# A change to a kernel

A Trainium2 kernel in raw Bass. Each change is traced through the code before it is run; then its result is given, and at the end why.

## The inputs

From the reference program:

~~~python
D_MODEL = 1024
BATCH = 1
SEQ = 256
DEPTH = 1
CHUNK = 64
PLE_DIM = 256
RMS_EPS = 1e-6
LN_EPS = 1e-5
SGU_HEADS = 8
SGU_HEAD_DIM = 128
SGU_WIDTH = SGU_HEADS * SGU_HEAD_DIM
SGU_LEN = 128
SSM_HEADS = 16
SSM_HEAD_DIM = 64
SSM_INNER = SSM_HEADS * SSM_HEAD_DIM
SSM_GROUPS = 4
SSM_STATE = 128
SSM_CONV = 4
SSD_CHUNK = 128
SSM_CONV_DIM = SSM_INNER + 2 * SSM_GROUPS * SSM_STATE
N_EXPERTS = 32
TOP_K = 4
D_FF_EXPERT = 1024
SWIGLU_LIMIT = 7.0
SWIGLU_ALPHA = 1.702
MOE_BLOCK = 256
OFF_U = 0
OFF_V = OFF_U + SGU_WIDTH
OFF_Z = OFF_V + SGU_WIDTH
OFF_XBC = OFF_Z + SSM_INNER
OFF_DT = OFF_XBC + SSM_CONV_DIM
OFF_GA = OFF_DT + SSM_HEADS
OFF_GB = OFF_GA + D_MODEL
IN_PROJ_DIM = OFF_GB + D_MODEL
kernel_name = "hybrid_sgu_ssd_moe_streaming_block"
_drawn_inputs = setup_inputs
def setup_inputs(seed: int = 0) -> dict:
    key = jax.random.key(seed)
    ks = iter(jax.random.split(key, 40))
    def nrm(shape, scale):
        return jax.random.normal(next(ks), shape, jnp.float32) * scale
    def gain(shape):
        return 1.0 + nrm(shape, 0.05)
    L = DEPTH
    dt0 = jnp.exp(jax.random.uniform(next(ks), (L, SSM_HEADS), jnp.float32)
                  * (math.log(0.1) - math.log(0.001)) + math.log(0.001))
    dt_bias = dt0 + jnp.log(-jnp.expm1(-dt0))
    a_log = jnp.log(jax.random.uniform(next(ks), (L, SSM_HEADS), jnp.float32, 1.0, 16.0))
    return {
        "x": nrm((BATCH, SEQ, D_MODEL), 1.0),
        "p": nrm((L, BATCH, SEQ, PLE_DIM), 1.0),
        "mix_norm": gain((L, D_MODEL)),
        "w_in": nrm((L, D_MODEL, IN_PROJ_DIM), D_MODEL ** -0.5),
        "sgu_ln_g": gain((L, SGU_WIDTH)),
        "sgu_ln_b": nrm((L, SGU_WIDTH), 0.02),
        "sgu_w": nrm((L, SGU_HEADS, SGU_LEN, SGU_LEN), SGU_LEN ** -0.5),
        "sgu_b": 1.0 + nrm((L, SGU_HEADS, SGU_LEN), 0.1),
        "conv_w": nrm((L, SSM_CONV, SSM_CONV_DIM), SSM_CONV ** -0.5),
        "conv_b": nrm((L, SSM_CONV_DIM), 0.02),
        "dt_bias": dt_bias,
        "a_log": a_log,
        "d_skip": 1.0 + nrm((L, SSM_HEADS), 0.1),
        "ssm_norm": gain((L, SSM_INNER)),
        "w_branch_a": nrm((L, SGU_WIDTH, D_MODEL), SGU_WIDTH ** -0.5),
        "w_branch_b": nrm((L, SSM_INNER, D_MODEL), SSM_INNER ** -0.5),
        "w_out": nrm((L, D_MODEL, D_MODEL), D_MODEL ** -0.5),
        "ffn_norm": gain((L, D_MODEL)),
        "w_router": nrm((L, D_MODEL, N_EXPERTS), D_MODEL ** -0.5),
        "b_router": nrm((L, N_EXPERTS), 0.01),
        "w1": nrm((L, N_EXPERTS, D_MODEL, 2 * D_FF_EXPERT), D_MODEL ** -0.5),
        "b1": nrm((L, N_EXPERTS, 2 * D_FF_EXPERT), 0.01),
        "w2": nrm((L, N_EXPERTS, D_FF_EXPERT, D_MODEL), D_FF_EXPERT ** -0.5),
        "b2": nrm((L, N_EXPERTS, D_MODEL), 0.01),
        "ple_norm": gain((L, D_MODEL)),
        "w_ple_gate": nrm((L, D_MODEL, D_MODEL), D_MODEL ** -0.5),
        "w_ple_proj": nrm((L, PLE_DIM, D_MODEL), PLE_DIM ** -0.5),
        "final_norm": gain((D_MODEL,)),
    }
def setup_inputs(seed=0):
    import zlib
    import numpy as np
    out = dict(_drawn_inputs(seed))
    spreads = {}
    factors = {'sgu_ln_b': 3.396, 'b1': 8.0, 'b2': 8.0, 'ple_norm': 7.762}
    for name, (base, spread) in spreads.items():
        noise = np.random.default_rng([zlib.crc32(name.encode()), seed]).standard_normal(out[name].shape)
        drawn = base * np.exp(spread * noise) if base else spread * noise
        out[name] = __import__('jax').numpy.asarray(drawn.astype(out[name].dtype))
    for name, factor in factors.items():
        out[name] = (out[name] * factor).astype(out[name].dtype)
    return out
~~~

## The kernel

This version passes the check below. Parts that the changes do not touch are left out, as marked.

~~~python
from contextlib import ExitStack
import concourse.bass as bass
from concourse import mybir
FP32 = mybir.dt.float32
FP32R = mybir.dt.float32r
I32 = mybir.dt.int32
ALU = mybir.AluOpType
ACT = mybir.ActivationFunctionType
AX = mybir.AxisListType
P = 128
D = 1024
TOKENS = 256
TT = TOKENS // P
KT = D // P
W = 512
HALVES = D // W
CHUNK = 64
SGU_HEADS = 8
HEADS = 16
# ... lines 20 to 26 left out
PLE = 256
E = 32
TOPK = 4
F = 1024
# ... lines 31 to 35 left out
OFF_U, OFF_V, OFF_Z, OFF_XBC = 0, D, 2 * D, 3 * D
OFF_DT = OFF_XBC + CONV_TILES * P
OFF_GA = OFF_DT + HEADS
OFF_GB = OFF_GA + D
SLOTS = 64
OVF = TOKENS * TOPK // SLOTS
RW1, RW2 = 2, 4
W1C, W2C = KT // RW1, KT // RW2
NCH = W1C + W2C
# ... lines 45 to 50 stand in the diff
WEIGHTS = [("xbc", b, j) for b in range(4) for j in range(2)]
WEIGHTS += [(n, b, kh) for n in NATURAL for b in range(2) for kh in range(2)]
HALF_OF = {name: i for i, name in enumerate(WEIGHTS)}
NB = 4
FIRST_WA = HALF_OF["wa", 0, 0]
SPLIT = HALF_OF["pg", 0, 0]
def unit_order():
    two = [(a, b) for a in range(TT) for b in range(2)]
    nat = lambda n: [(n, b, t) for b in range(HALVES) for t in range(TT)]
# ... lines 60 to 70 left out
    u += nat("z")
    u += [("state", h) for h in range(2)]
    u += [("yd", 0, 0), ("yd", 0, 1), ("yd", 1, 0), ("yo", 0), ("yd", 1, 1), ("yo", 1)]
# ... lines 74 to 83 stand in the diff
BANKS = 8
# ... lines 85 to 87 left out
def build(nc, x_in, p_in, mix_norm, w_in, sgu_ln_g, sgu_ln_b, sgu_w, sgu_b, conv_w, conv_b, dt_bias,
# ... lines 89 to 91 left out
    with ctx:
        def sb(name, shape, dt=FP32):
            return ctx.enter_context(nc.sbuf_tensor(name, shape, dt))
        def sem(name):
            return ctx.enter_context(nc.semaphore(name))
        def alias(name, at, shape, dt=FP32R):
# ... lines 98 to 101 left out
        X_AT, HT_AT = 0, TT * D * 4
        BLK_AT = HT_AT + KT * TOKENS * 4
        RING_AT = BLK_AT + NB * HALF * 4
        CHUNK_BYTES = 2 * F * 4
# ... lines 106 to 109 left out
        a_hi = alias("a_hi", X_AT, [P, KT, TOKENS])
        a_lo = alias("a_lo", HT_AT, [P, KT, TOKENS])
        b_hi = alias("b_hi", RING_AT + 6 * CHUNK_BYTES, [P, KT, TOKENS])
        b_lo = alias("b_lo", RING_AT + 7 * CHUNK_BYTES, [P, KT, TOKENS])
# ... lines 114 to 124 left out
        wring = sb("wring", [P, RING, 2 * F])
        xbcT = sb("xbcT", [P, CONV_TILES, TOKENS])
        vz = sb("vz", [P, 2, TT * D])
        u = sb("u", [P, TT, D])
        ga = sb("ga", [P, TT, D])
        gb = sb("gb", [P, TT, D])
# ... lines 131 to 139 left out
        wr = sb("wr", [P, KT, E])
# ... lines 141 to 166 left out
        def chunk(i, a=0, n=2 * F):
            return wring[:, i, a:a + n]
# ... lines 169 to 175 stand in the diff
        cbm = chunk(4, 512, 1024).rearrange("p (c g q) -> p c g q", c=TT, g=GROUPS)
# ... lines 177 to 183 left out
        ln_g, ln_b = chunk(10, 0, D), chunk(10, D, D)
        sgu_nat = chunk(11, 0, D).rearrange("p (g s) -> p g s", g=SGU_HEADS)
# ... lines 186 to 205 stand in the diff
        act_p = g_sb
        actT = xc[:, 2048:2560]
        y_sb = xc[:, 2560:3072]
        sel = xc[:, 3072:3200].rearrange("p (t s) -> p t s", t=TT)
        selg = xc[:, 3200:3456].rearrange("p (t s) -> p t s", t=TT)
        selgT = xc[:, 3456:3712].rearrange("p (t s) -> p t s", t=TT)
# ... lines 212 to 214 left out
        def table(at, n, rows=P):
# ... lines 216 to 219 left out
        gateT = table(832, TOKENS, E)
# ... lines 221 to 231 left out
        ecnt = table(1736, 4, E)
# ... lines 233 to 235 left out
        banks = [ctx.enter_context(nc.psum_tensor(f"bank{i}", [P, W], FP32)) for i in range(BANKS)]
        ACC = [[banks[t * 2 + dh] for dh in range(2)] for t in range(TT)]
        GLU, LIN, YB, TB = banks[4:8]
# ... lines 239 to 247 left out
        row_half_used = sem("row_half_used")
        wdt_high = sem("wdt_high")
        wdt_low = sem("wdt_low")
        act_high = sem("act_high")
# ... lines 252 to 258 left out
        b2_loaded = sem("b2_loaded")
        fnorm_loaded = sem("fnorm_loaded")
        pg_loaded = [sem(f"pg_loaded{i}") for i in range(4)]
        ovf_loaded = [sem(f"ovf_loaded{i}") for i in range(NCH)]
        b1_high = sem("b1_high")
        b1_low = sem("b1_low")
        wpp_loaded = sem("wpp_loaded")
        p_loaded = sem("p_loaded")
# ... lines 267 to 270 left out
        xn_done = sem("xn_done")
# ... lines 272 to 277 stand in the diff
        conv_done = sem("conv_done")
# ... lines 279 to 293 left out
        y_done = sem("y_done")
        yssq_done = sem("yssq_done")
# ... lines 296 to 298 left out
        merged = sem("merged")
# ... lines 300 to 309 left out
        chunk_used = sem("chunk_used")
# ... lines 311 to 320 left out
        y_copied = sem("y_copied")
        selT_filled = sem("selT_filled")
        selT_done = sem("selT_done")
# ... lines 324 to 327 left out
        acc_done = sem("acc_done")
# ... lines 329 to 349 left out
        def bank_of(name):
            return banks[UNIT[name] % BANKS]
        def wait_filled(eng, name):
            i = UNIT[name]
            eng.wait_ge(filled[i % BANKS], i // BANKS + 1)
        def wait_empty(eng, name):
            i = UNIT[name]
            if i >= BANKS:
                eng.wait_ge(drained[i % BANKS], i // BANKS)
        def wait_taken(eng, *names):
            for name in names:
                i = UNIT[name]
                eng.wait_ge(drained[i % BANKS], i // BANKS + 1)
        def all_of(kind):
            return [n for n in UNITS if n[0] == kind]
        def full(name):
            return filled[UNIT[name] % BANKS]
        def empty(name):
            return drained[UNIT[name] % BANKS]
# ... lines 369 to 384 left out
        def seg4(ap):
            return ap.rearrange("p (a b) -> p a b", b=P)
# ... lines 387 to 390 left out
        def _(sp):
# ... lines 392 to 404 left out
            def load(dst, src, done):
                sp.dma_start(dst, src).then_inc(done, 16)
# ... lines 407 to 436 left out
            def load_chunk(g):
                sp.dma_start(slots[g % NSLOT], chunk_src(g // NCH, g % NCH)).then_inc(loaded[g % NSLOT], 16)
            for i in range(NB, SPLIT):
                weights_used(sp, i - NB)
                load_half(i)
                if i == HALF_OF["gb", 0, 0]:
# ... lines 443 to 455 stand in the diff
                    load_chunk(3)
            for t in range(TT):
                load(x[:, t, :], x_in[0, t * P:(t + 1) * P, :], x_reloaded)
            sp.wait_ge(merged, 4)
# ... lines 460 to 462 left out
            wait_filled(sp, ("wo", 0, 1))
            load_chunk(4)
            load_chunk(5)
            sp.wait_ge(b1_low, 2)
            load(b2_all, b2[0], b2_loaded)
            wait_filled(sp, ("wo", 1, 1))
            for g in range(6, NSLOT):
                load_chunk(g)
# ... lines 471 to 488 stand in the diff
            n = sp.value_load(n_extra[0:1, 0:1], min_val=0, max_val=OVF - 1)
            with sp.If(n > 0):
                sp.wait_ge(ovf_dve, 5)
                with sp.Fori(0, n) as q:
                    e = sp.value_load(ids[0:1, bass.ds(q, 1)], min_val=0, max_val=E - 1)
                    for c in range(NCH):
                        sp.wait_ge(chunk_used, NCH * q + (NCH * E + max(0, c - 3)))
                        sp.dma_start(slots[OVF_SLOTS[c]], chunk_src(e, c)).then_inc(ovf_loaded[c], 16)
# ... lines 497 to 503 left out
        def _(pool):
# ... lines 505 to 519 left out
            def subtract(dst, raw, hi, done):
# ... lines 521 to 537 left out
        def _(pe):
            mm = nc.tensor.matmul
            def transposes(name, parts):
                wait_empty(pe, name)
                bank = bank_of(name)
                for i, part in enumerate(parts):
                    k, m = part.shape
                    last = nc.tensor.transpose(bank[0:m, i * P:i * P + k], part, ident[0:k, 0:k])
                last.then_inc(full(name), 1)
            def dense(name, lhsT, rhs):
                wait_empty(pe, name)
                n = len(lhsT)
                for k in range(n):
                    last = mm(bank_of(name)[:, :], lhsT[k], rhs[k], start=(k == 0), stop=(k == n - 1))
                last.then_inc(full(name), 1)
            def three(out, lhs, rhs, start, stop):
# ... lines 554 to 560 stand in the diff
                    for kh in range(2):
# ... lines 562 to 567 stand in the diff
                                last = three(bank_of((kind, b, t))[:, :], (hi[:, k, cols], lo[:, k, cols]),
                                             (high(i)[:, kk * W:(kk + 1) * W], blk_lo[:, i % NB, kk * W:(kk + 1) * W]),
# ... lines 570 to 577 stand in the diff
            pe.wait_ge(mix_loaded, 16)
            for h in range(HALVES):
# ... lines 580 to 611 left out
            for t in range(TT):
                for k in range(KT):
                    cols, heads = slice(t * P, (t + 1) * P), slice(k * HEADS, (k + 1) * HEADS)
# ... lines 615 to 702 left out
            wait_taken(pe, *all_of("yaT"))
            natural("wa", b_hi, b_lo, [0])
            pe.wait_ge(yb_done, 2)
            for t in range(TT):
# ... lines 707 to 728 stand in the diff
            def logits(t, h):
                wait_taken(pe, ("fT", t, h))
                for k in range(4 * h, 4 * h + 4):
# ... lines 732 to 752 stand in the diff
            rank = bank_of(name)
            mm(rank[:, 0:2 * E], strict[:], mask.rearrange("p t e -> p (t e)"), start=True, stop=False, skip_group_check=True)
            mm(rank[:, E:2 * E], ones[:], mask[:, 0, :], start=False, stop=True, skip_group_check=True)
            mm(rank[:, 2 * E:3 * E], ones[:], mask[:, 0, :], start=False, stop=False, skip_group_check=True)
            mm(rank[:, 2 * E:3 * E], ones[:], mask[:, 1, :], start=False, stop=True,
               skip_group_check=True).then_inc(full(name), 1)
# ... lines 759 to 765 left out
            def scatter(wait):
                wait()
                for t in range(TT):
                    for dh in range(2):
                        last = mm(ACC[t][dh][:, :], selgT[dh * SLOTS:(dh + 1) * SLOTS, t, :],
                                  y_sb[dh * SLOTS:(dh + 1) * SLOTS, :], start=False, stop=True, skip_group_check=True)
                return last
# ... lines 773 to 776 left out
            def streamed(j, r, i=0, **kind):
                def arrived(c):
# ... lines 779 to 785 stand in the diff
                    for kk in range(RW1):
# ... lines 787 to 792 left out
                    last.then_inc(chunk_used, 1)
# ... lines 794 to 796 left out
                for g, bank in enumerate((GLU, LIN)):
                    last = mm(bank[:, :], esel[:, :], b1_pair[:, g * W:(g + 1) * W], start=False, stop=True,
                              skip_group_check=True)
                last.then_inc(hid_filled, 1)
                def ready():
                    pe.wait_ge(sel_done, j + 2)
                    if not first:
                        pe.wait_ge(y_copied, j)
# ... lines 805 to 810 left out
                else:
                    pe.wait_ge(selT_done, j)
                if last_one:
                    scatter(lambda: None)
                pe.wait_ge(actv_done, j + 1)
# ... lines 816 to 832 stand in the diff
                for c in range(W2C):
                    arrived(W1C + c)
                    for kk in range(RW2):
                        for dh in range(2):
                            last = mm(YB[dh * SLOTS:(dh + 1) * SLOTS, :], actT[:, kk * P + c * SLOTS:kk * P + (c + 1) * SLOTS],
                                      at(W1C + c)[:, kk * D + dh * W:kk * D + (dh + 1) * W],
                                      start=(c == 0 and kk == 0), stop=(c == W2C - 1 and kk == RW2 - 1))
# ... lines 840 to 845 stand in the diff
                last = nc.tensor.transpose(TB[0:E, t * P:(t + 1) * P], gj[:, t, 0:E], ident[:])
            last.then_inc(gateT_filled, 1)
# ... lines 848 to 862 stand in the diff
                    last = mm(TB[0:E, 0:1], mask[:, t, :], ones[:, 0:1], start=(t == 0), stop=(t == TT - 1))
                last.then_inc(ovf_mm, 1)
                pe.wait_ge(ovf_dve, 1)
                mm(TB[0:E, 1:2], upper[0:E, 0:E], ecnt[:, 1:2], start=True, stop=True).then_inc(ovf_mm, 1)
# ... lines 867 to 877 left out
                mm(TB[0:1, 448:448 + OVF], row_id[:], onehot[0:E, E:E + OVF], start=True, stop=True).then_inc(ovf_mm, 1)
                pe.wait_ge(ovf_dve, 5)
# ... lines 880 to 893 stand in the diff
                    for i in range(4):
# ... lines 895 to 897 left out
            def gate(b, t, kh, to, at=0, n=W):
                pe.wait_ge(pg_low, 2 * b + kh + 1)
                pe.wait_ge(tail_low, TT * kh + t + 1)
                for k in range(4 * kh, 4 * kh + 4):
                    cols, tokens = slice(k * W + at, k * W + at + n), slice(t * P, (t + 1) * P)
# ... lines 903 to 918 left out
        def _(act):
            fn = nc.scalar.activation
            def split(i, parts=range(2)):
                act.wait_ge(blk_loaded[i % NB], 16 * (i // NB + 1))
                if i < XBC_HALVES:
                    for c in parts:
                        fn(column_half(high(i), c), column_half(blk[:, i % NB, :], c), ACT.Copy).then_inc(blk_high, 1)
                else:
                    fn(high(i), blk[:, i % NB, :], ACT.Copy).then_inc(blk_high, 1)
# ... lines 928 to 949 left out
            def high_parts(kind, dst):
                for t in range(TT):
                    for h in range(2):
                        name = (kind, t, h)
                        wait_filled(act, name)
                        fn(dst[:, 4 * h:4 * h + 4, t * P:(t + 1) * P], seg4(bank_of(name)[:, :]),
                           ACT.Copy).then_inc(act_high, 1)
# ... lines 957 to 979 left out
            def split_ahead(kind, b):
                for kh in range(2):
                    i = HALF_OF[kind, b, kh] + NB - 1
                    if i < SPLIT:
                        split(i)
            def natural(kind, func, dst):
                for b in range(HALVES):
                    if kind in NATURAL:
                        split_ahead(kind, b)
                    for t in range(TT):
                        wait_filled(act, (kind, b, t))
                        fn(dst[:, t, b * W:(b + 1) * W], bank_of((kind, b, t))[:, :], func).then_inc(empty((kind, b, t)), 1)
            def copy(name, dst, src=None):
                wait_filled(act, name)
                fn(dst, bank_of(name)[:, :] if src is None else src, ACT.Copy).then_inc(empty(name), 1)
# ... lines 995 to 1029 left out
            for b in range(HALVES):
                if b:
                    split_ahead("ga", b)
                for t in range(TT):
                    name = ("ga", b, t)
                    wait_filled(act, name)
                    fn(ga[:, t, b * W:(b + 1) * W], bank_of(name)[:, :], ACT.Sigmoid).then_inc(empty(name), 1)
            high_parts("yaT", b_hi)
            natural("gb", ACT.Sigmoid, gb)
            split_ahead("wa", 0)
# ... lines 1040 to 1058 stand in the diff
                    half = x[:, t, b * W:(b + 1) * W]
                    if b + t:
                        act.wait_ge(x1_sq, TT * b + t)
                    fn(x1_junk, half, ACT.Square, accum_out=ssq1[:, t, b:b + 1]).then_inc(x1_sq, 1)
                    if b + t == HALVES:
                        act.wait_ge(x1_sq, TT * HALVES)
# ... lines 1065 to 1068 left out
                    fn(xp[:, t, b * W:(b + 1) * W].rearrange("p (c k q) -> p c q k", k=RW1, q=P),
                       half.rearrange("p (c q k) -> p c q k", k=RW1, q=P), ACT.Copy).then_inc(xp_done, 1)
            fn(table_out[:, 1:2], ones[:, 0:1], ACT.Exp)
            act.wait_ge(neg_max, 1)
# ... lines 1073 to 1079 stand in the diff
                fn(sig_sb, g_sb, ACT.Sigmoid, scale=ALPHA).then_inc(msig_done, 1)
            def take_y(j):
                act.wait_ge(chunk_used, NCH * j + NCH)
                fn(y_sb, YB[:, :], ACT.Copy).then_inc(y_copied, 1)
            def gate_high(b, kh):
                act.wait_ge(pg_loaded[2 * b + kh], 16)
                act.wait_ge(chunk_used, NCH * E - NSLOT + 3 + b)
# ... lines 1087 to 1094 stand in the diff
            take_y(E - 1)
            act.wait_ge(extra_done, 1)
            n = act.value_load(n_extra[0:1, 0:1], min_val=0, max_val=OVF - 1)
            with act.If(n > 0):
# ... lines 1099 to 1110 stand in the diff
                for t in range(TT):
# ... lines 1112 to 1117 left out
            fn(rstd2[:], ssq[:], ACT.Sqrt, bias=eps[:], scale=1.0 / D).then_inc(x2_root, 1)
# ... lines 1119 to 1152 left out
        def _(dve):
# ... lines 1154 to 1156 left out
            def link(ins):
                steps[0] += 1
                ins.then_inc(dve_step, 1)
                dve.wait_ge(dve_step, steps[0])
            osteps = [0]
            def olink(ins):
                osteps[0] += 1
                ins.then_inc(ovf_step, 1)
                dve.wait_ge(ovf_step, osteps[0])
# ... lines 1166 to 1169 left out
            def low_parts(kind, hi, lo, n):
                for t in range(TT):
                    for h in range(2):
                        n += 1
                        dve.wait_ge(act_high, n)
                        cols = (slice(None), slice(4 * h, 4 * h + 4), slice(t * P, (t + 1) * P))
                        name = (kind, t, h)
                        tt(lo[cols], seg4(bank_of(name)[:, :]), hi[cols].bitcast(FP32),
                           ALU.subtract).then_inc(empty(name), 1)
            def weight_low(*halves):
                for i in halves:
                    dve.wait_ge(blk_high, rounded(i))
                    tt(blk_lo[:, i % NB, :], blk[:, i % NB, :], high(i).bitcast(FP32), ALU.subtract).then_inc(nat_low, 1)
# ... lines 1183 to 1339 left out
            def y_take(c, hf):
                name = ("yd", c, hf)
                cols = xs[:, c, hf * W:(hf + 1) * W]
# ... lines 1343 to 1371 left out
            def gate_a(b):
                for t in range(TT):
                    name = ("wa", b, t)
                    cols = ga[:, t, b * W:(b + 1) * W]
                    wait_filled(dve, name)
                    tt(cols, cols, bank_of(name)[:, :], ALU.mult).then_inc(empty(name), 1)
            weight_low(31, 32)
            gate_a(0)
            low_parts("ybT", a_hi, a_lo, 8)
# ... lines 1381 to 1397 stand in the diff
                cols = x[:, t, b * W:(b + 1) * W]
                wait_filled(dve, name)
                tt(cols, cols, bank_of(name)[:, :], ALU.add).then_inc(empty(name), 1)
            def residual_T(t, h):
                name = ("fT", t, h)
                wait_filled(dve, name)
                cp(hT[:, 4 * h:4 * h + 4, t * P:(t + 1) * P], seg4(bank_of(name)[:, :])).then_inc(empty(name), 1)
# ... lines 1405 to 1440 left out
            rank = bank_of(name)
# ... lines 1442 to 1448 left out
            def take_gathered():
                tt(xgT, YB[:, :].rearrange("p (k s) -> p k s", k=KT),
                   fgain[:, :].unsqueeze(2).to_broadcast([P, KT, SLOTS]), ALU.mult).then_inc(xg_done, 1)
            select(0)
            dve.wait_ge(gateT_filled, 1)
            cp(gateT, TB[0:E, 0:TOKENS]).then_inc(gateT_done, 1)
            cp(cnt, rank[0:1, 2 * E:3 * E]).then_inc(empty(("rank",)), 1)
            for r in range(4):
                rows = slice(r * E, (r + 1) * E)
# ... lines 1458 to 1463 stand in the diff
                link(stt(cov, cnt, float(m * SLOTS), cov, ALU.is_gt, ALU.add))
            link(nc.vector.reduce_sum(cnt[:, 0:1], cov, AX.X))
            cp(n_extra[:], cnt[:, 0:1]).then_inc(extra_done, 1)
            def expert(j, last_one=False):
                if not last_one:
                    select(j + 1)
                ts(esel[:, :], halves[:], onehot[:, bass.ds(j, 1)], None, ALU.mult)
                for t in range(TT):
                    last = ts(selg[:, t, :], slot_id[:], rj[:, t, bass.ds(j, 1)], gj[:, t, bass.ds(j, 1)],
                              ALU.is_equal, ALU.mult)
                last.then_inc(aux_done, 1)
                dve.wait_ge(hid_filled, j + 1)
                ts(g_sb, GLU[:, :], LIMIT, None, ALU.min).then_inc(g_done, 1)
                ts(lin_sb, LIN[:, :], LIMIT, -LIMIT, ALU.min, ALU.max).then_inc(loop_step, 1)
                dve.wait_ge(loop_step, 2 * j + 1)
                stt(act_sb, lin_sb, 1.0, g_sb, ALU.add, ALU.mult).then_inc(loop_step, 1)
                dve.wait_ge(loop_step, 2 * j + 2)
                dve.wait_ge(msig_done, j + 1)
                tt(act_p.rearrange("s (k p) -> s p k", k=RW2), act_sb.rearrange("s (p k) -> s p k", k=RW2),
                   sig_sb.rearrange("s (p k) -> s p k", k=RW2), ALU.mult).then_inc(actv_done, 1)
                if not last_one:
                    dve.wait_ge(gathered, j + 2)
                    take_gathered()
                dve.wait_ge(actT_filled, j + 1)
                cp(actT, TB[:, :]).then_inc(actT_done, 1)
                dve.wait_ge(selT_filled, j + 1)
                cp(selgT.rearrange("p t s -> p (t s)"), (GLU if last_one else TB)[:, 0:TT * P]).then_inc(selT_done, 1)
# ... lines 1491 to 1502 left out
            with dve.If(n > 0):
# ... lines 1504 to 1523 left out
                cp(ids[:], TB[0:1, 448:448 + OVF]).then_inc(ovf_dve, 1)
                dve.wait_ge(ovf_dve, 5)
                select(E)
                dve.wait_ge(gathered, E + 1)
# ... lines 1528 to 1533 stand in the diff
                    dve.wait_ge(acc_done, TT if h else t + 1)
                    tt(cols, cols, ACC[t][h][:, :], ALU.add).then_inc(x2_done, 1)
            for h in range(2):
                for t in range(TT):
                    cols = (slice(None), slice(4 * h, 4 * h + 4), slice(t * P, (t + 1) * P))
                    dve.wait_ge(tail_high, TT * h + t + 1)
                    tt(b_lo[cols], seg4(banks[4 + TT * h + t][:, :]), b_hi[cols].bitcast(FP32),
                       ALU.subtract).then_inc(tail_low, 1)
# ... lines 1542 to 1545 left out
            tt(ssq[:], ssq2[:, :, 0], ssq2[:, :, 1], ALU.add).then_inc(x2_sum, 1)
            dve.wait_ge(x2_root, 1)
            nc.vector.reciprocal(rstd2[:], rstd2[:]).then_inc(x2_rstd, 1)
# ... lines 1549 to 1555 stand in the diff
            embedded(0, 0, W, 1)
# ... lines 1557 to 1559 left out
            tt(sg[:, 1, 0:W], x[:, 1, 0:W], fnorm[:, 0:W], ALU.mult).then_inc(spread_done, 1)
            dve.wait_ge(x3_sq, 2)
            ts(part3[:, 0:1], ssq3[:, 0, 0:1], 1.0 / D, RMS_EPS, ALU.mult, ALU.add).then_inc(x3_part, 1)
# ... lines 1563 to 1599 left out
~~~

## The check

Each version is built for the chip and then run in the instruction-level simulator with its race detector on. The run must end, and the outputs must be finite and agree with the reference within bounds. A version can fail by a data race, a semaphore race, a deadlock, NaN or inf, wrong values, a read of memory that it has not written, or a refusal by the build. The simulator fills memory that was never written with NaN and refuses most reads of bytes that still belong to an earlier tile.

## Change 1, to the kernel above

~~~diff
--- before.py
+++ after.py
@@ -45,6 +45,9 @@
 RING = 2 * NCH
 NSLOT = 9
 GROUP = 3
+LOOPED = 21
+EMBED_AT = {24: (0, 0), 25: (0, 1), 26: (1, 0), 27: (1, 1)}
+BIAS_AT = {22: 0, 23: 1}
 OVF_SLOTS = (0, 1, 2, 8, 0, 1)
 HALF = KT * TOKENS
 NATURAL = ("v", "u", "z", "ga", "gb", "wa", "wb", "wo", "pg")
@@ -74,10 +77,10 @@
     u += nat("ga") + [("yaT", t, h) for t, h in two] + nat("gb")
     u += [("wa", 0, t) for t in range(TT)] + [("ybT", t, h) for t, h in two] + [("wa", 1, t) for t in range(TT)]
     u += nat("wb")
-    u += [("pT",)] + [("pp", 0, t) for t in range(TT)]
-    u += [("mT", t, h) for t, h in two] + [("pp", 1, 0)] + nat("wo")
+    u += [("mT", t, 0) for t in range(TT)] + [("wo", 0, t) for t in range(TT)]
+    u += [("mT", t, 1) for t in range(TT)] + [("wo", 1, t) for t in range(TT)]
     u += [("fT", t, h) for h in range(2) for t in range(TT)]
-    u += [("logit",), ("pp", 1, 1), ("rank",)]
+    u += [("logit",), ("rank",), ("pT",)]
     return u
 UNITS = unit_order()
 UNIT = {name: i for i, name in enumerate(UNITS)}
@@ -169,7 +172,7 @@
         v, z = (vz[:, i, :].rearrange("p (t n) -> p t n", t=TT) for i in range(2))
         def pair(ap):
             return ap.rearrange("p a n -> p (a n)")
-        slots = [pair(wring[:, 0:2, :]), pair(wring[:, 2:4, :]), pair(wring[:, 4:6, :]), pair(vz[:, :, :]),
+        slots = [pair(wring[:, 4:6, :]), pair(wring[:, 0:2, :]), pair(wring[:, 2:4, :]), pair(vz[:, :, :]),
                  pair(wring[:, 8:10, :]), pair(blk[:, 0:2, :]), pair(wring[:, 10:12, :]), pair(blk[:, 2:4, :]),
                  pair(wring[:, 6:8, :])]
         bnat = chunk(4, 0, 512).rearrange("p (g n) -> p g n", g=GROUPS)
@@ -186,20 +189,21 @@
         sgu_wT = chunk(11, D, D).rearrange("p (g s) -> p g s", g=SGU_HEADS)
         def flat(t):
             return t[:, :, :].rearrange("p a b -> p (a b)")
-        yproj = u
         xc = flat(xbcT)
-        wpp = xc[:, 0:TT * D].rearrange("p (k n) -> p k n", k=PLE // P)
+        wpp = u[:, :, :]
         sg = xc[:, 0:TT * D].rearrange("p (t n) -> p t n", t=TT)
         sq_junk = xc[:, 2 * D:2 * D + W]
         x1_junk = xc[:, 3072:3072 + W]
         pg = [slots[3], slots[4]]
-        pT = xc[:, 2048:2560].rearrange("p (k t) -> p k t", k=PLE // P)
+        pT = [xc[:, 3840:4096], flat(wr)]
         p_nat = xc[:, 2560:3072].rearrange("p (t n) -> p t n", t=TT)
         ssm_gain = xc[:, 3072:4096].rearrange("p (g n) -> p g n", g=GROUPS)
         mix_row = z[0:1, 0, :]
         fnorm = slots[7][:, 0:D]
         b2_all = gb[0:E, 0, :]
         b1_raw = gb[:, 0, :]
+        def yproj(t, b):
+            return u[:, t, 0:W] if b else gb[:, 0, t * W:(t + 1) * W]
         xp = ga
         xn = ga
         g_sb, sig_sb, lin_sb, act_sb = (xc[:, i * W:(i + 1) * W] for i in range(4))
@@ -272,6 +276,10 @@
         wr_scaled = sem("wr_scaled")
         x1_sq = sem("x1_sq")
         x1_part = sem("x1_part")
+        acc_zeroed = sem("acc_zeroed")
+        embed_filled = sem("embed_filled")
+        embed_done = sem("embed_done")
+        ovf_scattered = sem("ovf_scattered")
         x1_root = sem("x1_root")
         xp_done = sem("xp_done")
         tap_done = sem("tap_done")
@@ -443,13 +451,13 @@
                     wait_filled(sp, ("yo", 1))
                     load(ssm_gain.rearrange("p g n -> p (g n)"), vec(ssm_norm), ssm_loaded)
                     load(p_nat, p_in[0, 0].rearrange("(t p) n -> p t n", p=P), p_loaded)
+                if i == HALF_OF["gb", 0, 0]:
+                    sp.wait_ge(y_done, TT)
+                    load_chunk(0)
                 if i in (FIRST_WA + 1, FIRST_WA + 3):
-                    load_chunk((i - FIRST_WA) // 2)
-                if i == FIRST_WA + NB + 1:
-                    sp.wait_ge(y_done, TT)
-                    load_chunk(2)
-                if i == HALF_OF["wb", 0, 0]:
-                    sp.wait_ge(yssq_done, TT)
+                    load_chunk((i - FIRST_WA) // 2 + 1)
+                if i == HALF_OF["wa", 0, 0]:
+                    wait_filled(sp, ("yaT", 1, 1))
                     load(wpp, w_ple_proj[0].rearrange("(k p) n -> p k n", p=P), wpp_loaded)
                 if i == HALF_OF["wb", 1, 0]:
                     wait_filled(sp, ("ybT", 1, 1))
@@ -471,18 +479,26 @@
             for g in range(NSLOT, 2 * NCH):
                 sp.wait_ge(chunk_used, g - NSLOT + 1)
                 load_chunk(g)
-            with sp.Fori(0, (E - 2) // GROUP) as i:
+            with sp.Fori(0, (E - 2) // GROUP - 1) as i:
                 for r in range(GROUP):
                     for c in range(NCH):
                         g = NCH * (2 + r) + c
                         slot = g % NSLOT
                         sp.wait_ge(chunk_used, NCH * GROUP * i + (g - NSLOT + 1))
                         sp.dma_start(slots[slot], chunk_src(GROUP * i + (2 + r), c)).then_inc(loaded[slot], 16)
-            for b in range(HALVES):
-                sp.wait_ge(chunk_used, NCH * E - NSLOT + b + 1)
-                for kh in range(2):
-                    src = w_ple_gate[0, kh * W:(kh + 1) * W, b * W:(b + 1) * W].rearrange("(k p) n -> p k n", p=P)
-                    load(pg[b][:, kh * HALF:(kh + 1) * HALF].rearrange("p (k n) -> p k n", n=W), src, pg_loaded[2 * b + kh])
+            def load_gate(b, kh):
+                src = w_ple_gate[0, kh * W:(kh + 1) * W, b * W:(b + 1) * W].rearrange("(k p) n -> p k n", p=P)
+                load(pg[b][:, kh * HALF:(kh + 1) * HALF].rearrange("p (k n) -> p k n", n=W), src, pg_loaded[2 * b + kh])
+            for g in range(NCH * (E - GROUP), NCH * E):
+                if g == NCH * E - 1:
+                    sp.wait_ge(chunk_used, NCH * E - NSLOT + 1)
+                    load_gate(0, 0)
+                sp.wait_ge(chunk_used, g - NSLOT + 1)
+                load_chunk(g)
+            load_gate(0, 1)
+            sp.wait_ge(chunk_used, NCH * E - NSLOT + 2)
+            load_gate(1, 0)
+            load_gate(1, 1)
             sp.wait_ge(chunk_used, NCH * E - NSLOT + 5)
             load(fnorm, final_norm.partition_broadcast(P), fnorm_loaded)
             sp.wait_ge(extra_done, 1)
@@ -554,7 +570,7 @@
                 mm(out, lhs[1], rhs[0], start=start, stop=False)
                 mm(out, lhs[0], rhs[0], start=False, stop=False)
                 return mm(out, lhs[0], rhs[1], start=False, stop=stop)
-            def natural(kind, hi, lo, blocks=range(HALVES), between=None):
+            def natural(kind, hi, lo, blocks=range(HALVES), between=None, ready=None, after=None):
                 for b in blocks:
                     for t in range(TT):
                         wait_empty(pe, (kind, b, t))
@@ -562,6 +578,8 @@
                         i = HALF_OF[kind, b, kh]
                         pe.wait_ge(nat_low, i - XBC_HALVES + 1)
                         for t in range(TT):
+                            if ready is not None:
+                                ready(kh, t)
                             for kk in range(4):
                                 k = 4 * kh + kk
                                 cols = slice(t * P, (t + 1) * P)
@@ -570,8 +588,11 @@
                                              k == 0, k == KT - 1)
                             if kh == 1:
                                 last.then_inc(full((kind, b, t)), 1)
+                            if kh == 0 and t == TT - 1:
+                                last.then_inc(row_half_used, 1)
+                            if after is not None:
+                                after(b, kh, t)
                         if kh == 0:
-                            last.then_inc(row_half_used, 1)
                             if between is not None:
                                 between()
             pe.wait_ge(consts, 1)
@@ -707,22 +728,15 @@
                 for h in range(2):
                     transposes(("ybT", t, h), [z[:, t, (4 * h + i) * P:(4 * h + i + 1) * P] for i in range(4)])
             natural("wa", b_hi, b_lo, [1])
+            def merged_rows(h):
+                for t in range(TT):
+                    pe.wait_ge(merged, TT * h + t + 1)
+                    transposes(("mT", t, h), [ga[:, t, (4 * h + i) * P:(4 * h + i + 1) * P] for i in range(4)])
+            def after_wb(b, kh, t):
+                if (b, kh, t) == (1, 0, 1):
+                    merged_rows(0)
             wait_taken(pe, *all_of("ybT"))
-            natural("wb", a_hi, a_lo)
-            pe.wait_ge(p_loaded, 16)
-            transposes(("pT",), [p_nat[:, t, k * P:(k + 1) * P] for k in range(2) for t in range(TT)])
-            pe.wait_ge(wpp_loaded, 16)
-            wait_taken(pe, ("pT",))
-            def embed(b, t):
-                dense(("pp", b, t), [pT[:, k, t * P:(t + 1) * P] for k in range(2)],
-                      [wpp[:, k, b * W:(b + 1) * W] for k in range(2)])
-            embed(0, 0)
-            embed(0, 1)
-            for t in range(TT):
-                pe.wait_ge(merged, TT + t + 1)
-                for h in range(2):
-                    transposes(("mT", t, h), [ga[:, t, (4 * h + i) * P:(4 * h + i + 1) * P] for i in range(4)])
-            embed(1, 0)
+            natural("wb", a_hi, a_lo, after=after_wb)
             def residual(t, h):
                 wait_taken(pe, ("wo", h, t))
                 transposes(("fT", t, h), [x[:, t, (4 * h + i) * P:(4 * h + i + 1) * P] for i in range(4)])
@@ -732,21 +746,26 @@
                     last = mm(bank_of(("logit",))[:, t * E:(t + 1) * E], hT[:, k, t * P:(t + 1) * P], wr[:, k, :],
                               start=(t == 0 and k == 0), stop=(k == KT - 1), skip_group_check=True)
                 return last
-            def first_half():
-                for t in range(TT):
-                    residual(t, 0)
-            wait_taken(pe, *all_of("mT"))
-            natural("wo", b_hi, b_lo, [0])
-            natural("wo", b_hi, b_lo, [1], first_half)
-            pe.wait_ge(wr_scaled, 1)
-            wait_empty(pe, ("logit",))
+            def taken(kh, t):
+                wait_taken(pe, ("mT", t, kh))
+            def after_wo(b, kh, t):
+                if (b, kh, t) == (0, 0, 0):
+                    merged_rows(1)
+                if (b, kh, t) == (1, 0, 1):
+                    for r in range(TT):
+                        residual(r, 0)
+                if (b, kh, t) == (1, 1, 0):
+                    pe.wait_ge(wr_scaled, 1)
+                    wait_empty(pe, ("logit",))
+                    for r in range(TT):
+                        logits(r, 0)
+            natural("wo", b_hi, b_lo, ready=taken, after=after_wo)
             residual(0, 1)
-            logits(0, 0)
             residual(1, 1)
-            logits(1, 0)
             logits(0, 1)
             logits(1, 1).then_inc(full(("logit",)), 1)
-            embed(1, 1)
+            pe.wait_ge(p_loaded, 16)
+            transposes(("pT",), [p_nat[:, t, k * P:(k + 1) * P] for k in range(2) for t in range(TT)])
             name = ("rank",)
             wait_empty(pe, name)
             pe.wait_ge(mask_done, 1)
@@ -779,7 +798,7 @@
                     g = NCH * r + c
                     pe.wait_ge(loaded[g % NSLOT], 16 * (NCH * GROUP // NSLOT) * i + 16 * (g // NSLOT + 1))
                 expert(j, lambda c: slots[(NCH * r + c) % NSLOT], arrived, **kind)
-            def expert(j, at, arrived, first=False, last_one=False):
+            def expert(j, at, arrived, first=False, last_one=False, extra=None, alone=False):
                 pe.wait_ge(xg_done, j + 1)
                 for c in range(W1C):
                     arrived(c)
@@ -816,17 +835,14 @@
                 for i in range(RW2):
                     last = nc.tensor.transpose(TB[:, i * P:(i + 1) * P], act_p[:, i * P:(i + 1) * P], ident[:])
                 last.then_inc(actT_filled, 1)
-                if first:
-                    pe.wait_ge(b2_loaded, 16)
-                    wait_taken(pe, ("wo", 1, 1), ("logit",), ("pp", 1, 1), ("rank",))
-                    for t in range(TT):
-                        for dh in range(2):
-                            mm(ACC[t][dh][:, :], gateT[:, t * P:(t + 1) * P], b2_all[:, dh * W:(dh + 1) * W],
-                               start=True, stop=True)
+                if first or alone:
+                    pass
                 elif last_one:
                     selected(GLU)
                 else:
                     scatter(lambda: None)
+                if extra is not None:
+                    extra()
                 if not last_one:
                     pe.wait_ge(xg_done, j + 2)
                 pe.wait_ge(actT_done, j + 1)
@@ -840,6 +856,10 @@
                     last.then_inc(chunk_used, 1)
                 if not last_one:
                     selected(TB)
+                if alone:
+                    pe.wait_ge(y_copied, j + 1)
+                    pe.wait_ge(selT_done, j + 1)
+                    scatter(lambda: None).then_inc(ovf_scattered, 1)
             pe.wait_ge(gate_done, 1)
             wait_taken(pe, ("fT", 1, 1))
             for t in range(TT):
@@ -848,15 +868,44 @@
             def first_ready():
                 pe.wait_ge(sel_done, 1)
                 pe.wait_ge(xp_done, 2 * HALVES)
-                wait_taken(pe, ("fT", 0, 1))
+                wait_taken(pe, ("pT",))
             gather(first_ready)
+            def second_bias(dh):
+                pe.wait_ge(b2_loaded, 16)
+                for t in range(TT):
+                    mm(ACC[t][dh][:, :], gateT[:, t * P:(t + 1) * P], b2_all[:, dh * W:(dh + 1) * W],
+                       start=False, stop=True, skip_group_check=True)
+            def embed(b, t):
+                pe.wait_ge(wpp_loaded, 16)
+                for k in range(PLE // P):
+                    last = mm(LIN[:, :], pT[k][:, t * P:(t + 1) * P], wpp[:, k, b * W:(b + 1) * W],
+                              start=(k == 0), stop=(k == PLE // P - 1))
+                last.then_inc(embed_filled, 1)
+            wait_taken(pe, ("rank",))
             streamed(0, 0, first=True)
-            with pe.Fori(0, (E - 2) // GROUP) as i:
+            pe.wait_ge(acc_zeroed, 1)
+            with pe.Fori(0, LOOPED // GROUP) as i:
                 for r in range(1, GROUP + 1):
                     streamed(GROUP * i + r, r, i)
-            streamed(E - 1, E - 1, last_one=True)
+            for j in range(LOOPED + 1, E - 1):
+                extra = None
+                if j in BIAS_AT:
+                    extra = lambda: second_bias(BIAS_AT[j])
+                if j in EMBED_AT:
+                    extra = lambda: embed(*EMBED_AT[j])
+                if j - 1 in EMBED_AT:
+                    pe.wait_ge(embed_done, list(EMBED_AT).index(j - 1) + 1)
+                streamed(j, j, extra=extra)
             pe.wait_ge(extra_done, 1)
             n = pe.value_load(n_extra[0:1, 0:1], min_val=0, max_val=OVF - 1)
+            streamed(E - 1, E - 1, last_one=True)
+            pe.wait_ge(y_copied, E)
+            pe.wait_ge(selT_done, E)
+            for t in range(TT):
+                for dh in range(2):
+                    last = mm(ACC[t][dh][:, :], selgT[dh * SLOTS:(dh + 1) * SLOTS, t, :],
+                              y_sb[dh * SLOTS:(dh + 1) * SLOTS, :], start=False, stop=True, skip_group_check=True)
+                last.then_inc(acc_done, 1)
             with pe.If(n > 0):
                 pe.wait_ge(selT_done, E)
                 for t in range(TT):
@@ -880,14 +929,7 @@
                 pe.wait_ge(y_copied, E)
                 gather(lambda: pe.wait_ge(sel_done, E + 1))
                 with pe.Fori(0, n) as q:
-                    expert(q + E, lambda c: slots[OVF_SLOTS[c]], lambda c: pe.wait_ge(ovf_loaded[c], 16 * q + 16))
-            pe.wait_ge(y_copied, n + E)
-            pe.wait_ge(selT_done, n + E)
-            for t in range(TT):
-                for dh in range(2):
-                    last = mm(ACC[t][dh][:, :], selgT[dh * SLOTS:(dh + 1) * SLOTS, t, :],
-                              y_sb[dh * SLOTS:(dh + 1) * SLOTS, :], start=False, stop=True, skip_group_check=True)
-                last.then_inc(acc_done, 1)
+                    expert(q + E, lambda c: slots[OVF_SLOTS[c]], lambda c: pe.wait_ge(ovf_loaded[c], 16 * q + 16), alone=True)
             for h in range(2):
                 for t in range(TT):
                     pe.wait_ge(x2_done, TT * h + t + 1)
@@ -1040,19 +1082,19 @@
             high_parts("ybT", a_hi)
             split_ahead("wa", 1)
             split_ahead("wb", 0)
-            split_ahead("wb", 1)
-            def embed(b, t):
-                copy(("pp", b, t), yproj[:, t, b * W:(b + 1) * W])
-            copy(("pT",), pT, bank_of(("pT",))[:, :].rearrange("p (k t) -> p k t", k=2))
-            split_ahead("wo", 0)
-            embed(0, 0)
-            embed(0, 1)
-            high_parts("mT", b_hi)
-            embed(1, 0)
+            def merged_high(h):
+                for t in range(TT):
+                    name = ("mT", t, h)
+                    wait_filled(act, name)
+                    fn(b_hi[:, 4 * h:4 * h + 4, t * P:(t + 1) * P], seg4(bank_of(name)[:, :]), ACT.Copy).then_inc(act_high, 1)
+            merged_high(0)
+            split(HALF_OF["wo", 0, 1])
+            merged_high(1)
+            split(HALF_OF["wo", 1, 0])
+            split(HALF_OF["wo", 1, 1])
             act.wait_ge(b1_loaded, 16 * 4)
             fn(b1_pair[:, :], b1_raw, ACT.Copy).then_inc(b1_high, 1)
             fn(table_out[:, 0:1], ones[:, 0:1], ACT.Sqrt)
-            wait_taken(act, *all_of("mT"))
             for b in range(HALVES):
                 for t in range(TT):
                     wait_taken(act, ("wo", b, t))
@@ -1073,7 +1115,11 @@
             for t in range(TT):
                 last = fn(ex[:, t, :], lg[:, t, 0:E], ACT.Exp, bias=ngm[:, t:t + 1])
             last.then_inc(lexp_done, 1)
-            embed(1, 1)
+            name = ("pT",)
+            wait_filled(act, name)
+            for k in range(PLE // P):
+                last = fn(pT[k], bank_of(name)[:, k * TOKENS:(k + 1) * TOKENS], ACT.Copy)
+            last.then_inc(empty(name), 1)
             fn(table_out[:, 2:3], ones[:, 0:1], ACT.Sigmoid)
             def gated(j):
                 act.wait_ge(g_done, j + 1)
@@ -1087,8 +1133,15 @@
                 for k in range(4 * kh, 4 * kh + 4):
                     gain = paramT[:, ROWS["ple"] + k:ROWS["ple"] + k + 1]
                     fn(pg_hi[b][:, k * W:(k + 1) * W], pg[b][:, k * W:(k + 1) * W], ACT.Copy, scale=gain).then_inc(pg_high, 1)
-            with act.Fori(0, E - 1) as j:
+            with act.Fori(0, LOOPED + 1) as j:
                 gated(j)
+                take_y(j)
+            for j in range(LOOPED + 1, E - 1):
+                gated(j)
+                if j in EMBED_AT:
+                    b, t = EMBED_AT[j]
+                    act.wait_ge(embed_filled, list(EMBED_AT).index(j) + 1)
+                    fn(yproj(t, b), LIN[:, :], ACT.Copy).then_inc(embed_done, 1)
                 take_y(j)
             gated(E - 1)
             gate_high(0, 0)
@@ -1099,12 +1152,12 @@
                 with act.Fori(0, n) as q:
                     gated(q + E)
                     take_y(q + E)
-            gate_high(0, 1)
             for h in range(2):
                 for t in range(TT):
                     act.wait_ge(tail_filled, TT * h + t + 1)
                     fn(b_hi[:, 4 * h:4 * h + 4, t * P:(t + 1) * P], seg4(banks[4 + TT * h + t][:, :]),
                        ACT.Copy).then_inc(tail_high, 1)
+            gate_high(0, 1)
             gate_high(1, 0)
             gate_high(1, 1)
             for h in range(2):
@@ -1381,17 +1434,28 @@
             weight_low(33, 34)
             gate_a(1)
             wait_taken(dve, *all_of("wa"))
-            for name in all_of("wb"):
-                _, b, t = name
-                if t == 0:
-                    weight_low(35 + 2 * b, 36 + 2 * b)
-                cols = slice(b * W, (b + 1) * W)
-                wait_filled(dve, name)
-                tt(gb[:, t, cols], gb[:, t, cols], bank_of(name)[:, :], ALU.mult).then_inc(empty(name), 1)
-                wait_taken(dve, name)
-                tt(ga[:, t, cols], ga[:, t, cols], gb[:, t, cols], ALU.add).then_inc(merged, 1)
-            weight_low(39)
-            low_parts("mT", b_hi, b_lo, 12)
+            def merge(b):
+                for t in range(TT):
+                    name = ("wb", b, t)
+                    cols = slice(b * W, (b + 1) * W)
+                    wait_filled(dve, name)
+                    tt(gb[:, t, cols], gb[:, t, cols], bank_of(name)[:, :], ALU.mult).then_inc(empty(name), 1)
+                    wait_taken(dve, name)
+                    tt(ga[:, t, cols], ga[:, t, cols], gb[:, t, cols], ALU.add).then_inc(merged, 1)
+            def merged_low(h, n):
+                for t in range(TT):
+                    name = ("mT", t, h)
+                    cols = (slice(None), slice(4 * h, 4 * h + 4), slice(t * P, (t + 1) * P))
+                    dve.wait_ge(act_high, n + t + 1)
+                    tt(b_lo[cols], seg4(bank_of(name)[:, :]), b_hi[cols].bitcast(FP32), ALU.subtract).then_inc(empty(name), 1)
+            weight_low(35)
+            merge(0)
+            weight_low(36)
+            merged_low(0, 12)
+            merge(1)
+            weight_low(37)
+            merged_low(1, 14)
+            weight_low(38, 39)
             dve.wait_ge(x_reloaded, 16 * TT)
             def residual(b, t):
                 name = ("wo", b, t)
@@ -1458,6 +1522,10 @@
                 cp(onehot[rows, 0:E], ident[rows, rows])
             dve.wait_ge(gathered, 1)
             take_gathered()
+            for t in range(TT):
+                for dh in range(2):
+                    last = nc.vector.memset(ACC[t][dh][:, :], 0.0)
+            last.then_inc(acc_zeroed, 1)
             wait_taken(dve, ("rank",))
             link(ts(cov, cnt, float(SLOTS), None, ALU.is_gt))
             for m in (2, 3):
@@ -1528,6 +1596,8 @@
                 take_gathered()
                 with dve.Fori(0, n) as q:
                     expert(q + E)
+                dve.wait_ge(ovf_scattered, n)
+                olink(cp(ecnt[:, 0:1], ecnt[:, 1:2]))
             for h in range(2):
                 for t in range(TT):
                     cols = x[:, t, h * W:(h + 1) * W]
@@ -1549,7 +1619,7 @@
             def embedded(t, at, n, i):
                 cols = (slice(None), t, slice(at, at + n))
                 dve.wait_ge(tail_sig, i)
-                link(tt(sg[cols], sg[cols], yproj[cols], ALU.mult))
+                link(tt(sg[cols], sg[cols], yproj(t, at // W)[:, at % W:at % W + n], ALU.mult))
                 tt(x[cols], x[cols], sg[cols], ALU.add).then_inc(x3_done, 1)
             def finish(t, cols):
                 stt(xn[:, t, cols], x[:, t, cols], rstd3[:, t:t + 1], fnorm[:, cols], ALU.mult, ALU.mult).then_inc(out_ready, 1)
~~~

### Trace

1. Hunks in order.
   - Constants: `LOOPED = 21`, `EMBED_AT`, `BIAS_AT`.
   - `unit_order`: `mT`, `wo`, `logit`, `rank`, `pT` reordered, `pp` units gone.
   - `slots[0..2]` rotated over `wring[:, 0:6]`.
   - `wpp` becomes `u`; `pT` becomes `xc[:, 3840:4096]` plus `flat(wr)`; `yproj` becomes a function over `u` and `gb`.
   - Semaphores `acc_zeroed`, `embed_filled`, `embed_done`, `ovf_scattered` are added.
   - SP: chunks 0 to 2, `wpp`, the expert loop and the gate loads are retimed.
   - PE: `natural` gets the hooks `ready` and `after`; `mT`, `fT` and logits interleave with `wb` and `wo`; `pT` comes after the logits; the b2 bias moves to experts 22 and 23, embeds to 24 to 27; the last scatter precedes the overflow.
   - ACT: splits, `merged_high`, the `pT` copy, an unrolled tail of experts, `gate_high(0, 1)` later.
   - DVE: `merge`, `merged_low`, memset of `ACC`, the overflow fence, `embedded`.

2. Banks. The old order is consistent with `wo` on 0 to 3, `fT` on 4 to 7, `logit` 0, `pp 1 1` 1, `rank` 2, which fits the old waits for `ACC` and YB. Counting back puts `wb` on 4 to 7. New: `mT(t,0)` 0,1; `wo(0,t)` 2,3; `mT(t,1)` 4,5; `wo(1,t)` 6,7; `fT` 0 to 3; `logit` 4; `rank` 5; `pT` 6. YB is bank 6 and `first_ready` waits `wait_taken(pe, ("pT",))`. TB is bank 7, drained with `wo(1,1)` before `residual(1, 1)`. GLU and LIN are 4 and 5, and `wait_taken(pe, ("rank",))` precedes `streamed(0, 0, first=True)`. `rank` follows `mask_done`, which depends on the logits. The banks agree.

3. Does the zeroed `ACC` accumulate properly? DVE memsets banks 0 to 3, whose last contents (`fT`) DVE itself read. PE waits `acc_zeroed` before expert 1, the first to scatter. All later matmuls have `start=False`. The Trainium skill's PSUM page says engine writes leave the written-bits alone and that a seed of 0 is right whether a bit is set or clear. `second_bias` also uses `start=False`, so it adds. No `start=True` touches these banks in the expert stream. Closed.

4. Weight halves: `wb` = 32 to 35, `wo` = 36 to 39. ACT splits 33, 34, then 35, 36, `merged_high(0)`, 37, `merged_high(1)`, 38, 39. DVE does `weight_low(35)`, `merge(0)`, 36, `merged_low(0, 12)`, `merge(1)`, 37, `merged_low(1, 14)`, 38, 39. Every half appears once, in order, so the `nat_low` counts hold.

5. Is there a cycle? PE finishes `wb` block 0 with 32, 33, then half 34, then waits `merged` 1, 2. DVE needs half 35 split first; its buffer was freed by half 31. ACT's split of 36 needs half 32 used, already done. `wb(1)` kh 1 needs `nat_low` 28, half 35, given before `merge(0)`. `wo(0)` kh 0 needs half 36 and `mT(t,0)` taken, both before `merge(1)` on DVE. PE then waits `merged` 3, 4, which need only `wb(1,t)`. `wo(0)` kh 1 needs 37 and `merged_low(1)`. ACT's 37 needs half 33 used, 38 half 34, 39 half 35. No cycle. `row_half_used` is attached before the hook runs, at kh 0, t 1, so it still marks the right matmul. Act-high waits are 13, 14, 15, 16, matching the ACT order.

6. The `wo` hooks. After `(1,0,1)` PE transposes `fT(r,0)`, needing `wo(0,r)` taken. After `(1,1,0)` it waits for `fT(0,0)` and `fT(1,0)` taken and `wr_scaled`, before `wo(1,1)` is filled. If DVE ran `residual(1, 1)` before `residual_T(t, 0)`, that would be a cycle. The calls stand in left-out lines 1405 to 1440, so nothing printed shows one. `x` is loaded after `load_half(39)`, which needs half 35 used, so `a_hi` is free.

7. `wpp` in `u`: the load follows `wait_filled(sp, ("yaT", 1, 1))`, at half 28, whose own load already needed half 24 used, after `yaT` in PE order. The shape [P, 2, 1024] fits. Embed (0,0),(0,1) read columns 0:512 of both k; their outputs go to `gb[:, 0, :]`. Embed (1,0) reads 512:1024 and its output lands in `u[:, 0, 0:W]`; (1,1) again reads 512:1024. No unread half is overwritten. `gb` row 0 holds `b2_all`, read at experts 22 and 23, before expert 24's write, which waits `embed_filled` behind them on PE.

8. `pT`: the second half, `wr`, has 8·32 = 256 columns. ACT writes it after `pT` is filled, and PE issues those transposes behind `logits(1, 1)`; the skill says matmuls complete in program order. `xc[:, 3840:4096]` lies past `selgT` (ends 3712); what lines 212 to 214 place there is left out. `p_nat` overlaps `y_sb`, which ACT writes only after expert 0.

9. LIN reuse at expert 24: PE waits `actv_done`, so DVE has read LIN; embed writes it; ACT copies it; PE waits `embed_done` 1 before expert 25. The same holds for 25, 26, 27 with counts 2, 3, 4 before 26, 27, 28. ACT waits `embed_filled` after `gated(j)` and before `take_y(j)`, PE's order. The lambdas use `j` in the same trip, so late binding is harmless.

10. Loops. PE: 7 trips cover 1 to 21, then 22 to 30, then 31. ACT: 22 trips cover 0 to 21, then 22 to 30, then 31. SP: 9 trips cover experts 2 to 28; the tail range is 174 to 191, experts 29 to 31. At g = 191 `chunk_used` >= 184 frees chunk 183, and 183 % 9 = 3 = `pg[0]`. Then 185 frees 184, slot 4 = `pg[1]`. Closed.

11. Rotated slots: chunk 0 goes to `wring[:, 4:6]` after `y_done` = 2, the old wait for those bytes. Chunks 1 and 2 take the places of old 0 and 1 at the same trips. SP now waits `y_done` at half 24. With halves up to 24 issued, that hangs only if `y_done` needs half 25 or later; `yo` precedes `ga` in the units, and the DVE and ACT lines of `y_done` are left out.

12. Last scatter: PE waits `y_copied` E and `selT_done` E, then increments `acc_done` twice. Overflow experts are `alone`: each waits for its own copies and scatters itself, so nothing is scattered twice. DVE waits `ovf_scattered` n before it reads `ACC`.

13. `gate_high(0, 1)` now stands after `tail_high`. Printed DVE lines from `x2_done` through `tail_low` need no `pg_high`. The consumer producing `pg_low` is left out. PE's gate waits come after the tail transposes, so the printed order has no cycle.

14. `embedded` reads `yproj(t, at // W)` within one half: for `t=0, at=0, n=W` it is `gb[:, 0, 0:512]`, written at expert 24. Right tile.

15. Weighing: no printed line gives a certain fault. The riskiest new access is the accumulation onto DVE-zeroed `ACC`, closed by `pe.wait_ge(acc_zeroed, 1)` with a zero seed. The remaining risk is a deadlock through the left-out DVE order of steps 6 and 11. The forecast is a pass.

Verdict before the run: it passes the check (chance of passing: 77 in 100).

### Result

The version passed the check. It also gave the right result on a Trainium2 chip.

## Why change 1 passed

A near version failed with a data race:

~~~text
PsumBankConflict: PSUM bank conflict (core 0): PE WRITE(bank6) and the earlier DVE READ(bank6) both use PSUM bank 6, partitions 0-31, and nothing orders them: the earlier instruction is DVE instruction #279 and engine PE is only synchronized with DVE instructions through #277.
Prior Instruction I-4805 : DVE TensorCopy out=[dt.float32@hT_set+1672:[[2048, 1], [1, 32]]] in=[dt.float32@bank6_set+64:[[512, 1], [1, 32]]]  update:S[drained6]++1
[cut]
~~~

From that version to this one:

~~~diff
--- before.py
+++ after.py
@@ -81,5 +81,5 @@
     u += [("mT", t, 1) for t in range(TT)] + [("wo", 1, t) for t in range(TT)]
     u += [("fT", t, h) for h in range(2) for t in range(TT)]
-    u += [("logit",), ("pT",), ("rank",)]
+    u += [("logit",), ("rank",), ("pT",)]
     return u
 UNITS = unit_order()
@@ -277,5 +277,4 @@
         x1_sq = sem("x1_sq")
         x1_part = sem("x1_part")
-        pT_done = sem("pT_done")
         acc_zeroed = sem("acc_zeroed")
         embed_filled = sem("embed_filled")
@@ -870,5 +869,5 @@
                 pe.wait_ge(sel_done, 1)
                 pe.wait_ge(xp_done, 2 * HALVES)
-                wait_taken(pe, ("fT", 0, 1))
+                wait_taken(pe, ("pT",))
             gather(first_ready)
             def second_bias(dh):
@@ -879,9 +878,9 @@
             def embed(b, t):
                 pe.wait_ge(wpp_loaded, 16)
-                pe.wait_ge(pT_done, 1)
                 for k in range(PLE // P):
                     last = mm(LIN[:, :], pT[k][:, t * P:(t + 1) * P], wpp[:, k, b * W:(b + 1) * W],
                               start=(k == 0), stop=(k == PLE // P - 1))
                 last.then_inc(embed_filled, 1)
+            wait_taken(pe, ("rank",))
             streamed(0, 0, first=True)
             pe.wait_ge(acc_zeroed, 1)
@@ -1121,5 +1120,5 @@
             for k in range(PLE // P):
                 last = fn(pT[k], bank_of(name)[:, k * TOKENS:(k + 1) * TOKENS], ACT.Copy)
-            last.then_inc(pT_done, 1)
+            last.then_inc(empty(name), 1)
             fn(table_out[:, 2:3], ones[:, 0:1], ACT.Sigmoid)
             def gated(j):
@@ -1524,5 +1523,4 @@
             dve.wait_ge(gathered, 1)
             take_gathered()
-            dve.wait_ge(pT_done, 1)
             for t in range(TT):
                 for dh in range(2):
~~~

The easiest place to break was the hand-over of bank 6 from the rotating units to the fixed tile YB (`GLU, LIN, YB, TB = banks[4:8]`). Two lines decide it: the order `("logit",), ("rank",), ("pT",)`, which puts `rank` on bank 5 and `pT` on bank 6, and `wait_taken(pe, ("pT",))` in `first_ready`. The ACT copy now ends with `last.then_inc(empty(name), 1)`, so that wait orders the first `gather` behind the read of bank 6. Bank 5, which is LIN, is covered by `wait_taken(pe, ("rank",))` before `streamed(0, 0, first=True)`.

The near version had `pT` before `rank`, so `rank` sat on bank 6. The message names a DVE copy of 32 columns from offset 64 that updates `drained6`. That fits `cp(cnt, rank[0:1, 2 * E:3 * E])`. The PE write is not identified; likely it is the first `gather` into YB, whose only `wait_taken` in `first_ready` was for `("fT", 0, 1)`, a unit then on bank 2. PE was synchronized with DVE through #277, and the read was #279.

The rule is in the message: two engines using one PSUM bank and the same partitions must be ordered. The Trainium skill's PSUM page states the same hazard per bank and quadrant.

The trace in hindsight. Step 2 decided it: it counted `rank` to bank 5 and `pT` to bank 6 and named both waits that free YB and LIN. The near message's `drained6` confirms that count, since `rank` there stood one place later. Step 15 picked the zeroed `ACC` as the riskiest access. That access is sound, but the near run broke at bank 6.

The recount agrees for halves 32 to 39, `act_high` 13 to 16, chunks 174 to 191 and the waits 184 and 185.

Steps 6, 8, 11 and 13 rested on left-out lines. The pass settles that no deadlock arose in the run from the DVE order or `y_done`; the chip result was also right. Whether the overflow branch of step 12 executed is not shown.

To carry over. When units that rotate over PSUM banks are reordered just before fixed bank names take over, recount each last unit's bank and check that the first fixed write waits for that unit's reader.
